# A change to a kernel

A Trainium2 kernel in Tile for eight cores. Each change is traced through the code before it is run; then its result is given, and at the end why.

## The reference

~~~python
import jax, jax.numpy as jnp
from jax import lax
import numpy as np
D_MODEL = 1024
BATCH = 1
SEQ = 2048
DEPTH = 1
CTX_LEN = 256
GRID_W = 64
HG_HEADS = 8
HG_HEAD_DIM = 128
HG_WIDTH = HG_HEADS * HG_HEAD_DIM
CONV_GROUPS = 8
CONV_WIDTH = 1024
CONV_K = 3
MIX_WIDTH = HG_WIDTH + CONV_WIDTH
HG_COLS = 5 * HG_WIDTH
CONV_COLS = 4 * CONV_WIDTH
IN_COLS = HG_COLS + CONV_COLS
CHUNK = 64
EPS = 1e-6
kernel_name = 'hymba_hgrn2_shortconv_prefix_dit'
def rmsnorm(x, w):
    xf = x.astype(jnp.float32)
    y = xf * lax.rsqrt(jnp.mean(xf * xf, axis=-1, keepdims=True) + EPS)
    return (y * w.astype(jnp.float32)).astype(x.dtype)
def to_heads(z):
    b, t, _ = z.shape
    return z.reshape(b, t, HG_HEADS, HG_HEAD_DIM).transpose(0, 2, 1, 3)
def from_heads(z):
    b, h, t, d = z.shape
    return z.transpose(0, 2, 1, 3).reshape(b, t, h * d)
def lower_bound(logits, layer):
    sm = jax.nn.softmax(logits.astype(jnp.float32), axis=0)
    return jnp.cumsum(sm, axis=0)[layer]
def chunk_scan(q, k, v, logf, s0):
    b_, h_, t_, dk = q.shape
    dv = v.shape[-1]
    n = t_ // CHUNK
    split = lambda a: a.reshape(b_, h_, n, CHUNK, a.shape[-1]).transpose(2, 0, 1, 3, 4)
    mask = jnp.tril(jnp.ones((CHUNK, CHUNK), dtype=bool))[:, :, None]
    def step(S, inp):
        qc, kc, vc, gc = inp
        bcum = jnp.cumsum(gc, axis=2)
        diff = bcum[:, :, :, None, :] - bcum[:, :, None, :, :]
        decay = jnp.where(mask, jnp.exp(jnp.where(mask, diff, 0.0)), 0.0)
        attn = jnp.einsum('bhtk,bhsk,bhtsk->bhts', qc, kc, decay)
        o = jnp.einsum('bhts,bhsv->bhtv', attn, vc) + jnp.einsum('bhtk,bhkv->bhtv', qc * jnp.exp(bcum), S)
        b_last = bcum[:, :, -1, :]
        S_new = jnp.exp(b_last)[..., None] * S + jnp.einsum(
            'bhsk,bhsv->bhkv', kc * jnp.exp(b_last[:, :, None, :] - bcum), vc)
        return S_new, o
    s_fin, os_ = lax.scan(step, s0, (split(q), split(k), split(v), split(logf)))
    o = os_.transpose(1, 2, 0, 3, 4).reshape(b_, h_, t_, dv)
    return o, s_fin
def bidir_scan(q, k_f, k_b, v, g_f, g_b, s_f, s_b):
    flip = lambda a: jnp.flip(a, axis=2)
    o_f, sf = chunk_scan(q, k_f, v, g_f, s_f)
    o_b, sb = chunk_scan(flip(q), flip(k_b), flip(v), flip(g_b), s_b)
    return o_f + flip(o_b), sf, sb
def hgrn_prep(p_hg, lb_f, lb_b):
    q, i, zf, zb = [p_hg[..., j * HG_WIDTH:(j + 1) * HG_WIDTH].astype(jnp.float32) for j in range(4)]
    f_f = lb_f + (1.0 - lb_f) * jax.nn.sigmoid(zf)
    f_b = lb_b + (1.0 - lb_b) * jax.nn.sigmoid(zb)
    return (to_heads(q), to_heads(i), to_heads(1.0 - f_f), to_heads(jnp.log(f_f)),
            to_heads(1.0 - f_b), to_heads(jnp.log(f_b)))
def hgrn_out(o, gate, onorm_w, dtype):
    o = o * lax.rsqrt(jnp.mean(o * o, axis=-1, keepdims=True) + EPS) * onorm_w.astype(jnp.float32)
    return from_heads(o).astype(dtype) * jax.nn.silu(gate)
def conv3(u, w):
    pad = [(0, 0)] * (u.ndim - 2) + [(1, 1), (0, 0)]
    up = jnp.pad(u, pad)
    return w[0] * up[..., :-2, :] + w[1] * up[..., 1:-1, :] + w[2] * up[..., 2:, :]
def conv_branch(p_cv, w, grid):
    h, bg, cg, gate = [p_cv[..., j * CONV_WIDTH:(j + 1) * CONV_WIDTH] for j in range(4)]
    u = cg * h
    if grid:
        b_, t_, ch = u.shape
        rows = t_ // GRID_W
        v = conv3(u.reshape(b_, rows, GRID_W, ch), w).reshape(b_, t_, ch)
    else:
        v = conv3(u, w)
    return bg * v * jax.nn.silu(gate)
def setup_float32(seed: int = 0) -> dict:
    key = jax.random.key(0)
    ks = jax.random.split(key, 13)
    f32 = jnp.float32
    x = jax.random.normal(ks[0], (BATCH, SEQ, D_MODEL), f32)
    c = jax.random.normal(ks[1], (BATCH, D_MODEL), f32)
    ctx = jax.random.normal(ks[2], (BATCH, CTX_LEN, D_MODEL), f32)
    c_ctx = jax.random.normal(ks[3], (D_MODEL,), f32)
    norm_w = 1.0 + 0.02 * jax.random.normal(ks[4], (DEPTH, D_MODEL), f32)
    w_ada = 0.5 * D_MODEL ** -0.5 * jax.random.normal(ks[5], (DEPTH, D_MODEL, 3 * D_MODEL), f32)
    b_ada = 0.02 * jax.random.normal(ks[6], (DEPTH, 3 * D_MODEL), f32)
    w_in = D_MODEL ** -0.5 * jax.random.normal(ks[7], (DEPTH, D_MODEL, IN_COLS), f32)
    hg_lb_logits = 0.1 * jax.random.normal(ks[8], (2, DEPTH + 1, HG_WIDTH), f32)
    hg_onorm_w = 1.0 + 0.02 * jax.random.normal(ks[9], (DEPTH, HG_HEAD_DIM), f32)
    conv_w = CONV_K ** -0.5 * jax.random.normal(ks[10], (DEPTH, CONV_K, CONV_WIDTH), f32)
    w_out = MIX_WIDTH ** -0.5 * jax.random.normal(ks[11], (DEPTH, MIX_WIDTH, D_MODEL), f32)
    final_norm_w = 1.0 + 0.02 * jax.random.normal(ks[12], (D_MODEL,), f32)
    return {'x': x, 'c': c, 'ctx': ctx, 'c_ctx': c_ctx, 'norm_w': norm_w, 'w_ada': w_ada,
            'b_ada': b_ada, 'w_in': w_in, 'hg_lb_logits': hg_lb_logits, 'hg_onorm_w': hg_onorm_w,
            'conv_w': conv_w, 'w_out': w_out, 'final_norm_w': final_norm_w}
def reference_float32(x, c, ctx, c_ctx, norm_w, w_ada, b_ada, w_in, hg_lb_logits, hg_onorm_w,
              conv_w, w_out, final_norm_w):
    xc = ctx
    bsz = x.shape[0]
    for l in range(DEPTH):
        last = l == DEPTH - 1
        shift, scale, gate = jnp.split(jax.nn.silu(c) @ w_ada[l] + b_ada[l], 3, axis=-1)
        shift_c, scale_c, gate_c = jnp.split(jax.nn.silu(c_ctx) @ w_ada[l] + b_ada[l], 3, axis=-1)
        h = rmsnorm(x, norm_w[l]) * (1.0 + scale[:, None]) + shift[:, None]
        hc = rmsnorm(xc, norm_w[l]) * (1.0 + scale_c) + shift_c
        p = h @ w_in[l]
        pc = hc @ (w_in[l, :, :HG_COLS] if last else w_in[l])
        lb_f = lower_bound(hg_lb_logits[0], l)
        lb_b = lower_bound(hg_lb_logits[1], l)
        qc, vc, kcf, gcf, kcb, gcb = hgrn_prep(pc[..., :HG_COLS], lb_f, lb_b)
        s0 = jnp.zeros((bsz, HG_HEADS, HG_HEAD_DIM, HG_HEAD_DIM), jnp.float32)
        oc, s_f, s_b = bidir_scan(qc, kcf, kcb, vc, gcf, gcb, s0, s0)
        q, v, kf, gf, kb, gb = hgrn_prep(p[..., :HG_COLS], lb_f, lb_b)
        o, _, _ = bidir_scan(q, kf, kb, v, gf, gb, s_f, s_b)
        y_hg = hgrn_out(o, p[..., 4 * HG_WIDTH:HG_COLS], hg_onorm_w[l], x.dtype)
        y_cv = conv_branch(p[..., HG_COLS:], conv_w[l], grid=True)
        y = jnp.concatenate([y_hg, y_cv], axis=-1) @ w_out[l]
        if not last:
            yc_hg = hgrn_out(oc, pc[..., 4 * HG_WIDTH:HG_COLS], hg_onorm_w[l], xc.dtype)
            yc_cv = conv_branch(pc[..., HG_COLS:], conv_w[l], grid=False)
            yc = jnp.concatenate([yc_hg, yc_cv], axis=-1) @ w_out[l]
            xc = xc + gate_c * yc
        x = x + gate[:, None] * y
    return rmsnorm(x, final_norm_w)
_drawn_inputs = setup_float32
def setup_float32(seed=0):
    import zlib
    import numpy as np
    out = dict(_drawn_inputs(seed))
    spreads = {}
    factors = {'ctx': 64.0,
     'c_ctx': 64.0,
     'norm_w': 6.53,
     'b_ada': 2.905,
     'hg_lb_logits': 33.684,
     'hg_onorm_w': 64.0,
     'final_norm_w': 8.357}
    for name, (base, spread) in spreads.items():
        noise = np.random.default_rng([zlib.crc32(name.encode()), seed]).standard_normal(out[name].shape)
        drawn = base * np.exp(spread * noise) if base else spread * noise
        out[name] = __import__('jax').numpy.asarray(drawn.astype(out[name].dtype))
    for name, factor in factors.items():
        out[name] = (out[name] * factor).astype(out[name].dtype)
    return out
def setup_inputs():
    return {k: jnp.asarray(v).astype(jnp.bfloat16) for k, v in setup_float32(0).items()}
def reference(**inputs):
    out = reference_float32(**{k: v.astype(jnp.float32) for k, v in inputs.items()})
    return jax.tree.map(lambda v: v.astype(jnp.bfloat16), out)
~~~

## The kernel

This version passes the check below.

~~~python
from concourse import mybir
import concourse.bass as bass
from concourse.masks import make_identity
from concourse.libnrt import (
    PhysicalAddress,
    get_dma_mask_from_physical,
    logical_to_physical_core_id,
)
BF = mybir.dt.bfloat16
F32 = mybir.dt.float32
I32 = mybir.dt.int32
U16 = mybir.dt.uint16
A = mybir.AluOpType
AF = mybir.ActivationFunctionType
EPS = 1e-6
MESH = ("core_a", "core_b", "hbm")
GROUPS = [list(range(8))]
def input_shard_spec():
    return {
        "w_ada": (None, None, MESH),
        "b_ada": (None, MESH),
        "hg_lb_logits": (None, None, MESH),
        "conv_w": (None, None, MESH),
    }
def kernel(tc, ins, outs):
    nc = tc.nc
    out = outs[0]
    V, G, S, PE, SY = nc.vector, nc.gpsimd, nc.scalar, nc.tensor, nc.sync
    pid = SY.partition_id()
    with (
        tc.sbuf_pool(name="cst", bufs=1) as cst,
        tc.sbuf_pool(name="wk", bufs=1) as wk,
        tc.psum_pool(name="psum", bufs=2) as pp,
    ):
        def bank(tag, name, dt=F32, n=512):
            return pp.tile([128, n], dt, name=name, tag=tag)
        S.preload_act_table_set("silu_and_others")
        crow = cst.tile([16, 128], BF, name="crow")
        rows = cst.tile([19, 128], BF, name="rows")
        S.dma_start(out=crow[0:8, :], in_=ins["c"][0].rearrange("(k p) -> k p", p=128))
        SY.dma_start(out=crow[8:16, :], in_=ins["c_ctx"][:].rearrange("(k p) -> k p", p=128))
        wada = cst.tile([128, 8, 384], BF, name="wada", tag="ycv0")
        S.dma_start(out=wada[:], in_=ins["w_ada"][0].rearrange("(k p) c -> p k c", p=128))
        SY.dma_start(out=rows[16:19, :], in_=ins["b_ada"][0].rearrange("(k p) -> k p", p=128))
        G.dma_start(out=rows[0:8, :], in_=ins["norm_w"][0].rearrange("(k p) -> k p", p=128))
        G.dma_start(out=rows[8:12, :], in_=ins["hg_lb_logits"][:, :, :].rearrange("a b p -> (a b) p"))
        G.dma_start(out=rows[12:15, :], in_=ins["conv_w"][0])
        G.dma_start(out=rows[15:16, :], in_=ins["hg_onorm_w"][:, :])
        xo = [cst.tile([128, 1024], BF, name=f"xo{h}") for h in range(2)]
        xc = cst.tile([32, 1024], BF, name="xc", tag="xc")
        for h in range(2):
            for gg in range(2):
                SY.dma_start(out=xo[h][64 * gg:64 * gg + 64, :],
                             in_=ins["x"][0, bass.ds(pid * 64 + 512 * (2 * h + gg), 64), :])
        SY.dma_start(out=xc[:], in_=ins["ctx"][0, bass.ds(pid * 32, 32), :])
        W = [cst.tile([128, 8, 128], BF, name=f"W{j}", tag=f"W{j}") for j in range(9)]
        wv = ins["w_in"][0].rearrange("(k p) (j c) -> p j k c", p=128, j=9)
        wo = [None] + [cst.tile([128, 4, 1024], BF, name=f"wo{q_}") for q_ in range(1, 4)]
        def load_w(j, after=None):
            if after is not None:
                V.tensor_copy(out=W[j][0:1, 0, 0:1], in_=after)
            return SY.dma_start(out=W[j][:], in_=wv[:, j, :, bass.ds(pid * 128, 128)])
        load_w(2)
        ident = cst.tile([128, 128], BF, name="ident")
        make_identity(nc, ident[:])
        ones = cst.tile([128, 128], BF, name="ones")
        V.memset(ones[:], 1.0)
        mhalf = cst.tile([128, 4], F32, name="mhalf")
        V.memset(mhalf[:], -0.5)
        ip = cst.tile([128, 32], I32, name="ip")
        it = cst.tile([128, 32], I32, name="it")
        G.iota(ip[:], pattern=[[0, 32]], base=0, channel_multiplier=1)
        G.iota(it[:], pattern=[[1, 32]], base=0, channel_multiplier=0)
        V.tensor_scalar(out=ip[:], in0=ip[:], scalar1=31, scalar2=None, op0=A.bitwise_and)
        V.tensor_tensor(out=ip[:], in0=ip[:], in1=it[:], op=A.bitwise_xor)
        masks = cst.tile([128, 5, 32], U16, name="masks")
        for l in range(5):
            V.tensor_scalar(out=masks[:, l, :], in0=ip[:], scalar1=float(1 << l), scalar2=None, op0=A.is_ge)
        startup = tc.manual_schedule(engines={mybir.EngineType.PE, mybir.EngineType.Activation, mybir.EngineType.DVE})
        startup.__enter__()
        pc0 = bank("tp", "pc0", BF, 1024)
        PE.transpose(pc0[:, 0:16], crow[:, :], ident[0:16, 0:16])
        sc = cst.tile([128, 2, 8], BF, name="sc")
        S.activation(out=sc[:].rearrange("p a k -> p (a k)"), in_=pc0[:, 0:16], func=AF.Silu)
        pada = bank("tp", "pada")
        for b in range(3):
            for k in range(8):
                PE.matmul(pada[:, 2 * b:2 * b + 2], lhsT=wada[:, k, b * 128:(b + 1) * 128],
                          rhs=sc[:, :, k], start=(k == 0), stop=(k == 7))
        pcol = bank("lv", "pcol", BF, 1024)
        PE.transpose(pcol[:, 0:19], rows[:, :], ident[0:19, 0:19])
        cols = cst.tile([128, 35], F32, name="cols")
        V.tensor_copy(out=cols[:, 16:35], in_=pcol[:, 0:19])
        ada1 = cst.tile([128, 3, 2], F32, name="ada1")
        ada = cst.tile([128, 8, 6], F32, name="ada")
        V.tensor_tensor(out=ada1[:], in0=pada[:, 0:6].rearrange("p (b v) -> p b v", b=3),
                        in1=cols[:, 32:35].unsqueeze(2).broadcast_to([128, 3, 2]), op=A.add)
        load_w(3, ada1[0:1, 0, 0:1])
        hT = [cst.tile([128, 8, 512 if g < 4 else 256], BF, name=f"hT{g}", tag=f"hT{g}") for g in range(5)]
        acc = tc.collective(replica_groups=GROUPS, shared_outs=[ada[:]] + [t[:] for t in hT], sems=6)
        cc = acc.__enter__()
        inc = cc.remote_dma_broadcast_einops(
            ada[:], ada1[:].rearrange("p b v -> p (b v)"), remote_sem=cc.sems[5], repeat="R p f -> S p R f")
        cc.wait_inc(cc.sems[5], inc, acquire=[ada[:]])
        ssq = cst.tile([128, 3], F32, name="ssq")
        rr = cst.tile([128, 3], F32, name="rr")
        junk = cst.tile([128, 1024], BF, name="junk")
        hs = [cst.tile([128, 8, 2, 64], BF, name=f"hs{h}", tag=f"hs{h}") for h in range(2)] + [cst.tile([128, 8, 32], BF, name="hs2")]
        def stats(h):
            n = 128 if h < 2 else 32
            x = (xo + [xc])[h]
            S.activation(out=junk[0:n, :], in_=x[:], func=AF.Square, accum_out=ssq[0:n, h:h + 1])
            sl = slice(h, h + 1)
            G.tensor_scalar(out=rr[0:n, sl], in0=ssq[0:n, sl], scalar1=1.0 / 1024, scalar2=EPS, op0=A.mult, op1=A.add)
            G.tensor_tensor(out=rr[0:n, sl], in0=rr[0:n, sl], in1=mhalf[0:n, 0:1], op=A.pow)
            dg = wk.tile([128, 128], BF, name="dg", tag="dg", bufs=2)
            V.tensor_scalar(out=dg[0:n, 0:n], in0=ident[0:n, 0:n], scalar1=rr[0:n, sl], scalar2=None, op0=A.mult)
            pts = []
            for b in range(2):
                pt = bank("pj" if h == 0 else "cj" if h == 1 else "tp", f"pt{h}b{b}")
                for k in range(4):
                    PE.matmul(pt[:, k * n:(k + 1) * n], lhsT=x[:, (4 * b + k) * 128:(4 * b + k + 1) * 128],
                              rhs=dg[0:n, 0:n], start=True, stop=True)
                pts.append(pt)
            return pts
        def evac(h, pts):
            n, v = (128, 0) if h < 2 else (32, 1)
            for k in range(8):
                i = pts[k // 4][:, (k % 4) * n:(k % 4 + 1) * n]
                if h < 2:
                    i = i.rearrange("p (g t) -> p g t", g=2)
                    o = hs[h][:, k]
                else:
                    o = hs[h][:, k, :]
                if k % 2 == 0:
                    V.tensor_scalar(out=o, in0=i, scalar1=gs[:, v, k:k + 1],
                                    scalar2=sh[:, v, k:k + 1], op0=A.mult, op1=A.add)
                else:
                    S.activation(out=o, in_=i, func=AF.Identity, scale=gs[:, v, k:k + 1], bias=sh[:, v, k:k + 1])
        def share(g):
            src = hs[g // 2][:, :, g % 2, :] if g < 4 else hs[2][:]
            return cc.remote_dma_broadcast_einops(hT[g][:], src, remote_sem=cc.sems[g], repeat="R p k t -> S p k (R t)")
        def arrive(g, inc):
            cc.wait_inc(cc.sems[g], inc, acquire=[hT[g][:]])
        def proj(j, g, tag):
            n = 512 if g < 4 else 256
            ps = bank(tag, f"pj{j}g{g}")
            for k in range(8):
                PE.matmul(ps[:, 0:n], lhsT=W[j][:, k, :], rhs=hT[g][:, k, :], start=(k == 0), stop=(k == 7))
            return ps
        NCH = (8, 8, 2)
        th, T, T16, K, Q, q, VT = [], [], [], [], [], [], []
        for h in range(3):
            n = NCH[h]
            T.append([cst.tile([128, 2, 128 >> l, n], F32, name=f"T{h}{l}", tag=f"T{n}_{l}", bufs=2 if l == 7 else 1) for l in range(8)])
            th.append([T[h][0][:, d] for d in range(2)])
            T16.append([cst.tile([128, 2, 128 >> l, n], BF, name=f"Tb{h}{l}", tag=f"Tb{n}_{l}") for l in range(7)])
            K.append(cst.tile([128, 2, 128, n], BF, name=f"K{h}"))
            VT.append(cst.tile([128, n, 128], BF, name=f"VT{h}"))
            if h < 2:
                Q.append(cst.tile([128, 2, 128, n], BF, name=f"Q{h}"))
                q.append(cst.tile([128, 128, n], BF, name=f"q{h}", tag="q", bufs=2))
        def place(g):
            return (g // 2, 4 * (g % 2), 4) if g < 4 else (2, 0, 2)
        def zproj(g):
            h, c0, n = place(g)
            for d in range(2):
                ps = proj(2 + d, g, "pj")
                S.activation(out=th[h][d][:, :, c0:c0 + n].rearrange("p t c -> p c t"),
                             in_=ps[:, 0:128 * n].rearrange("p (c t) -> p c t", t=128), func=AF.Tanh, scale=0.5)
                f = th[h][d][:, :, c0:c0 + n]
                S.activation(out=f, in_=f, func=AF.Identity, scale=fb[:, d:d + 1], bias=fa[:, d:d + 1])
        def qproj(g):
            h, c0, n = place(g)
            ps = proj(0, g, "pj")
            S.activation(out=q[h][:, :, c0:c0 + n].rearrange("p t c -> p c t"),
                         in_=ps[:].rearrange("p (c t) -> p c t", t=128), func=AF.Copy)
        def vproj(g):
            h, c0, n = place(g)
            ps = bank("pj", f"pj1g{g}")
            for i in range(n):
                for k in range(8):
                    mm = PE.matmul(ps[:, i * 128:(i + 1) * 128], lhsT=hT[g][:, k, 128 * i:128 * i + 128],
                                   rhs=W[1][:, k, :], start=(k == 0), stop=(k == 7))
            S.activation(out=VT[h][:, c0:c0 + n, :].rearrange("p c v -> p (c v)"), in_=ps[:, 0:128 * n], func=AF.Copy)
            return mm
        def fprep(h):
            for d in range(2):
                V.tensor_scalar(out=K[h][:, d], in0=th[h][d], scalar1=-1.0, scalar2=1.0, op0=A.mult, op1=A.add)
            for l in range(7):
                S.activation(out=T16[h][l][:], in_=T[h][l][:], func=AF.Copy)
                src = T[h][l][:].rearrange("p d (b e) c -> p (d b) e c", e=2)
                node = G.tensor_tensor(out=T[h][l + 1][:].rearrange("p d b c -> p (d b) c"),
                                       in0=src[:, :, 0, :], in1=src[:, :, 1, :], op=A.mult)
            return node
        def scale_blocks(h, l, arr, d, e):
            n, c = NCH[h], 1 << l
            x = arr[:, :, :, :].rearrange("p m (b e i) c -> p m b e i c", e=2, i=c)
            t = T16[h][l][:].rearrange("p d (b e) c -> p d b e c", e=2)
            dT, dA = d
            nb = 64 >> l
            a = x[:, dA, :, e]
            V.tensor_tensor(out=a, in0=a,
                            in1=t[:, dT, :, 1 - e, :].unsqueeze(2).broadcast_to([128, nb, c, n]), op=A.mult)
        def update(h, l):
            scale_blocks(h, l, K[h], (0, 0), 0)
            scale_blocks(h, l, K[h], (1, 1), 1)
            if h < 2:
                scale_blocks(h, l, Q[h], (0, 1), 1)
                scale_blocks(h, l, Q[h], (1, 0), 0)
        def interleaved(arr, l, j, ch):
            c = 1 << l
            full = arr[:]
            pstride = full.ap[0][0]
            off = full.offset + (32 * j) * 8 + ch
            return bass.AP(full.tensor, off, [[pstride, 128], [2 * c * 8, 16 // c], [128 * 8 + c * 8, 2], [8, c]])
        def merged(arr, l):
            c = 1 << l
            full = arr[:]
            x = cst.tile([128, 128, 8], BF, name="X", tag=f"hs{l % 2}")
            S.activation(
                out=x[:].rearrange("p (b e i) c -> p b e (i c)", e=2, i=c), func=AF.Copy,
                in_=bass.AP(full.tensor, full.offset,
                            [[full.ap[0][0], 128], [2 * c * 8, 64 // c], [128 * 8 + c * 8, 2], [1, 8 * c]]))
            return x
        At = []
        def intra(h):
            At.append(cst.tile([128, 8, 128], BF, name=f"At{h}"))
            at = At[h]
            D = wk.tile([128, 8, 32], BF, name="D", tag="D", bufs=2)
            kd = cst.tile([128, 128, 8], BF, name="kd", tag="xc")
            V.tensor_tensor(out=kd[:], in0=K[h][:, 0], in1=K[h][:, 1], op=A.add)
            ps = bank("lv", f"lvd{h}")
            for ch in range(8):
                for j in range(4):
                    b = slice(32 * j, 32 * j + 32)
                    PE.matmul(ps[b, 32 * ch:32 * ch + 32], lhsT=kd[:, b, ch], rhs=q[h][:, b, ch],
                              start=True, stop=True, tile_position=(0, 32 * j))
            S.activation(out=D[:].rearrange("p c t -> p (c t)"), in_=ps[:, 0:256], func=AF.Copy)
            V.tensor_tensor(out=Q[h][:, 1], in0=q[h][:], in1=T16[h][0][:, 0], op=A.mult)
            V.tensor_tensor(out=Q[h][:, 0], in0=q[h][:], in1=T16[h][0][:, 1], op=A.mult)
            for l in range(5):
                ps = bank("lv", f"lv{l}h{h}")
                x = merged(K[h], l)
                for ch in range(8):
                    for j in range(4):
                        PE.matmul(ps[32 * j:32 * j + 32, 32 * ch:32 * ch + 32], lhsT=x[:, 32 * j:32 * j + 32, ch],
                                  rhs=interleaved(Q[h], l, j, ch), start=True, stop=True, tile_position=(0, 32 * j))
                V.copy_predicated(out=D[:], mask=masks[:, l, :].unsqueeze(1).broadcast_to([128, 8, 32]),
                                  data=ps[:, 0:256].rearrange("p (c t) -> p c t", t=32))
                update(h, l)
            for j in range(4):
                b = slice(32 * j, 32 * j + 32)
                V.tensor_copy(out=at[b, :, b], in_=D[b, :, :])
            ps = bank("lv", f"lv5h{h}")
            for ch in range(8):
                for j in range(4):
                    b = slice(32 * j, 32 * j + 32)
                    o = slice(32 * (j ^ 1), 32 * (j ^ 1) + 32)
                    PE.matmul(ps[b, 32 * ch:32 * ch + 32], lhsT=K[h][:, j & 1, b, ch], rhs=Q[h][:, (j & 1) ^ 1, o, ch],
                              start=True, stop=True, tile_position=(0, 32 * j))
            for j in range(4):
                b = slice(32 * j, 32 * j + 32)
                o = slice(32 * (j ^ 1), 32 * (j ^ 1) + 32)
                S.activation(out=at[b, :, o], in_=ps[b, 0:256].rearrange("p (c t) -> p c t", t=32), func=AF.Copy)
            update(h, 5)
            ps = bank("lv", f"lv6h{h}")
            for ch in range(8):
                for j in range(4):
                    b = slice(32 * j, 32 * j + 32)
                    e = j // 2
                    o = slice(64 * (1 - e), 64 * (1 - e) + 64)
                    PE.matmul(ps[b, 64 * ch:64 * ch + 64], lhsT=K[h][:, e, b, ch], rhs=Q[h][:, 1 - e, o, ch],
                              start=True, stop=True, tile_position=(0, 32 * j))
            for e in range(2):
                b = slice(64 * e, 64 * e + 64)
                o = slice(64 * (1 - e), 64 * (1 - e) + 64)
                S.activation(out=at[b, :, o], in_=ps[b, :].rearrange("p (c t) -> p c t", t=64), func=AF.Copy)
            update(h, 6)
        KT = [cst.tile([128, 2, n, 128], BF, name=f"KT{h}", tag=f"KT{n}", bufs=1 if n == 2 else 2) for h, n in enumerate(NCH)]
        def ktrans(h):
            n = NCH[h]
            for d in range(2):
                ps = bank("tp", f"kt{h}{d}", BF, 1024)
                for ch in range(n):
                    PE.transpose(ps[:, ch * 128:(ch + 1) * 128], K[h][:, d, :, ch], ident[:])
                S.activation(out=KT[h][:, d].rearrange("p c k -> p (c k)"), in_=ps[:, 0:128 * n], func=AF.Copy)
        St = [[cst.tile([128, 8, 128], BF, name=f"St{d}{h}") for h in range(2)] for d in range(2)]
        sctx = cst.tile([128, 2, 128], BF, name="sctx")
        def state(d, c):
            return St[d][c // 8][:, c % 8, :]
        def ubank(d, chunks):
            ps = bank(("tp", "pj")[d], f"u{d}c{chunks[0]}")
            for i, c in enumerate(chunks):
                h, ch = (2, c - 16) if c >= 16 else (c // 8, c % 8)
                PE.matmul(ps[:, 128 * i:128 * i + 128], lhsT=KT[h][:, d, ch, :], rhs=VT[h][:, ch, :], start=True, stop=True)
            return ps
        def decay(d, c):
            h, ch = (2, c - 16) if c >= 16 else (c // 8, c % 8)
            return T[h][7][:, d, 0, ch:ch + 1]
        def ctx_states():
            for d in range(2):
                order = ((16, 17), (17, 16))[d]
                ps = ubank(d, order)
                V.tensor_copy(out=sctx[:, d, :], in_=ps[:, 0:128])
                V.scalar_tensor_tensor(out=state(d, 0 if d == 0 else 15), in0=sctx[:, d, :], scalar=decay(d, order[1]),
                                       in1=ps[:, 128:256], op0=A.mult, op1=A.add)
        def chain(plan):
            banks = [ubank(d, ch) for d, ch in plan]
            for i in range(4):
                for (d, ch), ps in zip(plan, banks):
                    c = ch[i]
                    nx = c + 1 if d == 0 else c - 1
                    if 0 <= nx <= 15:
                        V.scalar_tensor_tensor(out=state(d, nx), in0=state(d, c), scalar=decay(d, c),
                                               in1=ps[:, 128 * i:128 * i + 128], op0=A.mult, op1=A.add)
        yhg = [cst.tile([128, 8, 128], BF, name=f"yhg{h}") for h in range(2)]
        ycv = [cst.tile([128, 8, 128], BF, name=f"ycv{h}", tag=f"ycv{h}") for h in range(2)]
        sg = [cst.tile([128, 512], BF, name=f"sg{g}", tag=f"sg{g}") for g in range(4)]
        def slot(y, g):
            return y[g // 2][:, :, 64 * (g % 2):64 * (g % 2) + 64]
        def byrank(a):
            return a.rearrange("p (r i) -> p r i", i=64)
        def outputs(g):
            h, c0 = g // 2, 4 * (g % 2)
            po = bank("lv" if g >= 2 else "pj", f"po{g}")
            for i in range(4):
                ch, c = c0 + i, 4 * g + i
                o = po[:, i * 128:(i + 1) * 128]
                PE.matmul(o, lhsT=VT[h][:, ch, :], rhs=At[h][:, ch, :], start=True, stop=False)
                PE.matmul(o, lhsT=state(0, c), rhs=Q[h][:, 1, :, ch], start=False, stop=False)
                PE.matmul(o, lhsT=state(1, c), rhs=Q[h][:, 0, :, ch], start=False, stop=True)
            sq = wk.tile([128, 512], BF, name="sq", tag="sq", bufs=2)
            S.activation(out=sq[:], in_=po[:], func=AF.Square)
            p2 = bank("tp", f"pss{g}")
            for i in range(4):
                PE.matmul(p2[:, i:i + 1], lhsT=sq[:, 128 * i:128 * i + 128], rhs=ones[:, 0:1], start=True, stop=True)
            r4 = wk.tile([128, 4], F32, name="r4", tag="r4", bufs=2)
            V.tensor_scalar(out=r4[:], in0=p2[:, 0:4], scalar1=1.0 / 128, scalar2=EPS, op0=A.mult, op1=A.add)
            G.tensor_tensor(out=r4[:], in0=r4[:], in1=mhalf[:], op=A.pow)
            pr = bank("lv" if g >= 2 else "pj", f"pr{g}")
            d4 = wk.tile([128, 4, 128], BF, name="d4", tag="d4", bufs=1)
            for i in range(4):
                V.tensor_scalar(out=d4[:, i, :], in0=ident[:], scalar1=r4[:, i:i + 1], scalar2=None, op0=A.mult)
            PE.matmul(pr[:], lhsT=ones[:], rhs=d4[:].rearrange("p i t -> p (i t)"), start=True, stop=True)
            rs_ = wk.tile([128, 512], BF, name="rs_", tag="sq", bufs=2)
            S.activation(out=rs_[:], in_=pr[:], func=AF.Copy)
            y1 = wk.tile([128, 512], BF, name="y1", tag="y1", bufs=1)
            V.scalar_tensor_tensor(out=y1[:], in0=po[:], scalar=cols[:, 31:32], in1=rs_[:], op0=A.mult, op1=A.mult)
            V.tensor_tensor(out=slot(yhg, g), in0=byrank(y1[:]), in1=byrank(sg[g][:]), op=A.mult)
        up = [cst.tile([128, 8, 66], BF, name=f"up{i}") for i in range(2)]
        for u in up:
            V.memset(u[:, :, 0:1], 0.0)
            V.memset(u[:, :, 65:66], 0.0)
        def conv(g):
            ps = proj(7, g, "cj")
            cg = wk.tile([128, 512], BF, name="cg", tag="cg", bufs=2)
            S.activation(out=cg[:], in_=ps[:], func=AF.Copy)
            ps = proj(5, g, "cj")
            u = up[g % 2]
            V.tensor_tensor(out=u[:, :, 1:65], in0=ps[:].rearrange("p (r w) -> p r w", w=64),
                            in1=cg[:].rearrange("p (r w) -> p r w", w=64), op=A.mult)
            a = [wk.tile([128, 8, 64], BF, name=f"cva{t}", tag=f"cva{t}", bufs=1) for t in range(3)]
            for t in range(3):
                V.tensor_scalar(out=a[t][:], in0=u[:, :, t:t + 64], scalar1=cols[:, 28 + t:29 + t], scalar2=None, op0=A.mult)
            V.tensor_tensor(out=a[0][:], in0=a[0][:], in1=a[1][:], op=A.add)
            V.tensor_tensor(out=a[0][:], in0=a[0][:], in1=a[2][:], op=A.add)
            ps = proj(8, g, "cj")
            sl = wk.tile([128, 512], BF, name="sl", tag="sl", bufs=2)
            S.activation(out=sl[:], in_=ps[:], func=AF.Silu)
            ps = proj(6, g, "cj")
            bv = wk.tile([128, 512], BF, name="bv", tag="bv", bufs=2)
            V.tensor_tensor(out=bv[:], in0=ps[:], in1=a[0][:].rearrange("p r w -> p (r w)"), op=A.mult)
            V.tensor_tensor(out=slot(ycv, g), in0=byrank(bv[:]), in1=byrank(sl[:]), op=A.mult)
        def gate(g):
            ps = proj(4, g, "cj")
            return S.activation(out=sg[g][:], in_=ps[:], func=AF.Silu)
        yar = [[cst.tile([128, 8, 128], BF, name=f"yar{b}{h}", tag=f"W{2 * b + h}") for h in range(2)] for b in range(2)]
        def a2a(b, h):
            sem = ycc.sems[2 * b + h]
            n = ycc.remote_dma_broadcast_einops(yar[b][h][:], (yhg, ycv)[b][h][:], remote_sem=sem,
                                                rearrange="R p S f -> S p R f")
            ycc.wait_inc(sem, n, acquire=[yar[b][h][:]])
        p0 = stats(0)
        p1 = stats(1)
        p2 = stats(2)
        warm = bank("lv", "warm")
        for _ in range(10):
            PE.matmul(warm[:, 0:128], lhsT=ones[:], rhs=ones[:], start=True, stop=True)
        adav = ada[:].rearrange("p r (b v) -> p v (r b)", v=2)
        gs = cst.tile([128, 2, 8], F32, name="gs")
        sh = cst.tile([128, 2, 8], F32, name="sh")
        for v in range(2):
            V.scalar_tensor_tensor(out=gs[:, v, :], in0=adav[:, v, 8:16], scalar=1.0,
                                   in1=cols[:, 16:24], op0=A.add, op1=A.mult)
            V.tensor_copy(out=sh[:, v, :], in_=adav[:, v, 0:8])
        fa = cst.tile([128, 2], F32, name="fa")
        fb = cst.tile([128, 2], F32, name="fb")
        dl = cst.tile([128, 2], F32, name="dl")
        lg = cols[:, 24:28].rearrange("p (a b) -> p a b", b=2)
        V.tensor_tensor(out=dl[:], in0=lg[:, :, 0], in1=lg[:, :, 1], op=A.subtract)
        S.activation(out=dl[:], in_=dl[:], func=AF.Tanh, scale=0.5)
        V.tensor_scalar(out=fb[:], in0=dl[:], scalar1=-0.25, scalar2=0.25, op0=A.mult, op1=A.add)
        V.tensor_scalar(out=fa[:], in0=dl[:], scalar1=0.25, scalar2=0.75, op0=A.mult, op1=A.add)
        evac(0, p0)
        i0, i1 = share(0), share(1)
        load_w(0, hs[0][0:1, 7, 0, 0:1])
        load_w(1, hs[0][0:1, 7, 0, 0:1])
        for _ in range(36):
            PE.matmul(warm[:, 0:128], lhsT=ones[:], rhs=hs[0][:, 7].rearrange("p g t -> p (g t)"), start=True, stop=True)
        evac(1, p1)
        evac(2, p2)
        i2, i3, i4 = share(2), share(3), share(4)
        startup.__exit__(None, None, None)
        for j in (4, 7, 5, 8, 6):
            wl = load_w(j, hs[2][0:1, 7, 0:1])
        fnw = cst.tile([128, 1024], BF, name="fnw")
        with tc.issue_after(wl.ins):
          for q_ in (2, 3, 1):
            SY.dma_start(out=wo[q_][:], in_=ins["w_out"][0, 512 * q_:512 * q_ + 512].rearrange("(k p) c -> p k c", p=128))
          SY.dma_start(out=fnw[:], in_=ins["final_norm_w"][:].unsqueeze(0).broadcast_to([128, 1024]))
        for g, i in enumerate((i0, i1, i2, i3, i4)):
            arrive(g, i)
        acc.__exit__(None, None, None)
        def halfproj(h):
            for p in (zproj, qproj, vproj):
                p(2 * h)
                mm = p(2 * h + 1)
            return mm
        mm0 = halfproj(0)
        tree0 = fprep(0)
        intra(0)
        halfproj(1)
        zproj(4)
        vproj(4)
        tree1 = fprep(1)
        intra(1)
        gbc = cst.tile([128, 1024], BF, name="gbc")
        for hh in range(2):
            pg = bank("tp", f"pg{hh}")
            for i in range(4):
                dgf = wk.tile([128, 128], BF, name="dgf", tag="dgf", bufs=2)
                V.tensor_scalar(out=dgf[:], in0=ident[:], scalar1=adav[:, 0, 16 + 4 * hh + i:17 + 4 * hh + i],
                                scalar2=None, op0=A.mult)
                with tc.issue_after(mm0.ins):
                    PE.matmul(pg[:, i * 128:(i + 1) * 128], lhsT=ones[:], rhs=dgf[:], start=True, stop=True)
            S.activation(out=gbc[:, 512 * hh:512 * hh + 512], in_=pg[:], func=AF.Copy)
        tree2 = fprep(2)
        for l in range(7):
            update(2, l)
        ktrans(2)
        ctx_states()
        ktrans(0)
        chain([(0, (0, 1, 2, 3))])
        chain([(0, (4, 5, 6, 7))])
        for g in (2, 3, 0, 1):
            last = gate(g)
        ktrans(1)
        chain([(1, (15, 14, 13, 12)), (0, (8, 9, 10, 11))])
        chain([(1, (11, 10, 9, 8)), (0, (12, 13, 14, 15))])
        ybl = tc.collective(replica_groups=GROUPS, shared_outs=[t[:] for y in yar for t in y], sems=4)
        ycc = ybl.__enter__()
        for g in (2, 3):
            outputs(g)
        a2a(0, 1)
        chain([(1, (7, 6, 5, 4))])
        chain([(1, (3, 2, 1, 0))])
        for g in (1, 0):
            outputs(g)
        a2a(0, 0)
        wo[0] = cst.tile([128, 4, 1024], BF, name="wo0", tag="T8_0")
        SY.dma_start(out=wo[0][:], in_=ins["w_out"][0, 0:512].rearrange("(k p) c -> p k c", p=128))
        for q_ in (2, 3, 1, 0):
            with tc.issue_after((tree0 if q_ == 2 else tree2).ins):
                for k in range(4):
                    G.tensor_tensor(out=wo[q_][:, k, :], in0=wo[q_][:, k, :], in1=gbc[:], op=A.mult)
        for g in (2, 3, 0, 1):
            conv(g)
            if g % 2:
                a2a(1, g // 2)
        ybl.__exit__(None, None, None)
        fin = [[cst.tile([128, 8, 512], BF, name=f"fin{h}{c}", tag=f"hT{2 * h + c}") for c in range(2)] for h in range(2)]
        with tc.collective(replica_groups=GROUPS, shared_outs=[fin[h][c][:] for h in range(2) for c in range(2)], sems=4) as fcc:
            for h in (1, 0):
                pc = [bank("lv" if h else "tp", f"pc{h}{c}") for c in range(2)]
                s2 = wk.tile([128, 4], F32, name="s2", tag="s2", bufs=2)
                for b in (1, 0):
                    for c in range(2):
                        cs = slice(512 * c, 512 * c + 512)
                        if b:
                            PE.matmul(pc[c][:], lhsT=ident[:], rhs=xo[h][:, cs], start=True, stop=False)
                        for r in range(8):
                            PE.matmul(pc[c][:], lhsT=yar[b][h][:, r, :], rhs=wo[2 * b + r // 4][:, r % 4, cs],
                                      start=False, stop=(b == 0 and r == 7))
                for c in range(2):
                    S.activation(out=junk[:, 512 * c:512 * c + 512], in_=pc[c][:], func=AF.Square, accum_out=s2[:, c:c + 1])
                    if c == 0:
                        V.tensor_scalar(out=s2[:, 2:3], in0=s2[:, 0:1], scalar1=1.0 / 1024, scalar2=EPS, op0=A.mult, op1=A.add)
                V.tensor_scalar(out=s2[:, 3:4], in0=s2[:, 1:2], scalar1=1.0 / 1024, scalar2=s2[:, 2:3], op0=A.mult, op1=A.add)
                G.tensor_tensor(out=s2[:, 3:4], in0=s2[:, 3:4], in1=mhalf[:, 0:1], op=A.pow)
                for c in range(2):
                    cs = slice(512 * c, 512 * c + 512)
                    fo = cst.tile([128, 512], BF, name=f"fo{h}{c}", tag=f"sg{2 * h + c}")
                    V.scalar_tensor_tensor(out=fo[:], in0=pc[c][:], scalar=s2[:, 3:4], in1=fnw[:, cs], op0=A.mult, op1=A.mult)
                    r_ = fcc.sems[2 * h + c]
                    for arm in tc.SwitchCoreId([mybir.EngineType.Pool], n=128):
                        r = arm.logical % 8
                        base = arm.logical - r
                        t = logical_to_physical_core_id(base)
                        pa = PhysicalAddress.from_phys(t)
                        m = get_dma_mask_from_physical(int(arm) % 128, t)
                        fcc.remote_dma(fin[h][c][:, r, :], fo[:], remote_sem=r_, pid=pa.pnc, routing_id=pa.rid,
                                      dma_engine_mask=m)
                        if r == 0 and c == 1:
                            tot = sum(bin(get_dma_mask_from_physical(logical_to_physical_core_id(base + s), t)).count("1")
                                      for s in range(8))
                            for cc_ in range(2):
                                fcc.wait_inc(fcc.sems[2 * h + cc_], tot, acquire=[fin[h][cc_][:]])
                with tc.If(pid == 0):
                    for c in range(2):
                        for gg in range(2):
                            SY.dma_start(out=out[0, 512 * (2 * h + gg):512 * (2 * h + gg) + 512,
                                                 512 * c:512 * c + 512].rearrange("(r i) c -> i r c", i=64),
                                         in_=fin[h][c][64 * gg:64 * gg + 64, :, :])
~~~

## The check

Each version is built for the chip and then run in the instruction-level simulator with its race detector on. The run must end, and the outputs must be finite and agree with the reference within bounds. A version can fail by a data race, a semaphore race, a deadlock, NaN or inf, wrong values, a read of memory that it has not written, or a refusal by the build. The simulator fills memory that was never written with NaN and refuses most reads of bytes that still belong to an earlier tile. Tile gives a tile its slot at its first write; tiles of one tag take their slots in the order in which the code first writes them, while other ready work may be reordered; a deadlock over slots is found when the kernel is built.

## Change 1, to the kernel above

~~~diff
--- before.py
+++ after.py
@@ -56,6 +56,9 @@
         W = [cst.tile([128, 8, 128], BF, name=f"W{j}", tag=f"W{j}") for j in range(9)]
         wv = ins["w_in"][0].rearrange("(k p) (j c) -> p j k c", p=128, j=9)
         wo = [None] + [cst.tile([128, 4, 1024], BF, name=f"wo{q_}") for q_ in range(1, 4)]
+        wos = cst.tile([128, 3, 4, 128], BF, name="wos", tag="KT8", bufs=2)
+        wos0 = cst.tile([128, 4, 128], BF, name="wos0")
+        woc = ins["w_out"][0].rearrange("(q k p) c -> p q k c", p=128, k=4)
         def load_w(j, after=None):
             if after is not None:
                 V.tensor_copy(out=W[j][0:1, 0, 0:1], in_=after)
@@ -97,7 +100,7 @@
                         in1=cols[:, 32:35].unsqueeze(2).broadcast_to([128, 3, 2]), op=A.add)
         load_w(3, ada1[0:1, 0, 0:1])
         hT = [cst.tile([128, 8, 512 if g < 4 else 256], BF, name=f"hT{g}", tag=f"hT{g}") for g in range(5)]
-        acc = tc.collective(replica_groups=GROUPS, shared_outs=[ada[:]] + [t[:] for t in hT], sems=6)
+        acc = tc.collective(replica_groups=GROUPS, shared_outs=[ada[:]] + [t[:] for t in hT + wo[1:]], sems=9)
         cc = acc.__enter__()
         inc = cc.remote_dma_broadcast_einops(
             ada[:], ada1[:].rearrange("p b v -> p (b v)"), remote_sem=cc.sems[5], repeat="R p f -> S p R f")
@@ -132,7 +135,7 @@
                     o = hs[h][:, k]
                 else:
                     o = hs[h][:, k, :]
-                if k % 2 == 0:
+                if k < 4:
                     V.tensor_scalar(out=o, in0=i, scalar1=gs[:, v, k:k + 1],
                                     scalar2=sh[:, v, k:k + 1], op0=A.mult, op1=A.add)
                 else:
@@ -415,12 +418,27 @@
         for j in (4, 7, 5, 8, 6):
             wl = load_w(j, hs[2][0:1, 7, 0:1])
         fnw = cst.tile([128, 1024], BF, name="fnw")
+        V.tensor_copy(out=wos0[0:1, 0, 0:1], in_=hs[2][0:1, 7, 0:1])
+        V.tensor_copy(out=wos[0:1, 0, 0, 0:1], in_=hs[2][0:1, 7, 0:1])
+        for q_ in range(4):
+            SY.dma_start(out=wos[:, q_ - 1] if q_ else wos0[:], in_=woc[:, q_, :, bass.ds(pid * 128, 128)])
+        dgf = wk.tile([128, 128], BF, name="dgf")
+        V.tensor_scalar(out=dgf[:], in0=ident[:], scalar1=ada1[:, 2, 0:1], scalar2=None, op0=A.mult)
+        gbc = cst.tile([128, 128], BF, name="gbc")
+        pg = bank("tp", "pg")
+        PE.matmul(pg[:, 0:128], lhsT=ones[:], rhs=dgf[:], start=True, stop=True)
+        S.activation(out=gbc[:], in_=pg[:, 0:128], func=AF.Copy)
+        V.tensor_tensor(out=wos[:].rearrange("p q k c -> p (q k) c"), in0=wos[:].rearrange("p q k c -> p (q k) c"),
+                        in1=gbc[:].unsqueeze(1).broadcast_to([128, 12, 128]), op=A.mult)
+        V.tensor_tensor(out=wos0[:], in0=wos0[:], in1=gbc[:].unsqueeze(1).broadcast_to([128, 4, 128]), op=A.mult)
         with tc.issue_after(wl.ins):
-          for q_ in (2, 3, 1):
-            SY.dma_start(out=wo[q_][:], in_=ins["w_out"][0, 512 * q_:512 * q_ + 512].rearrange("(k p) c -> p k c", p=128))
           SY.dma_start(out=fnw[:], in_=ins["final_norm_w"][:].unsqueeze(0).broadcast_to([128, 1024]))
         for g, i in enumerate((i0, i1, i2, i3, i4)):
             arrive(g, i)
+        iw = [cc.remote_dma_broadcast_einops(wo[q_][:], wos[:, q_ - 1], remote_sem=cc.sems[5 + q_],
+                                             repeat="R p k c -> S p k (R c)") for q_ in (1, 2, 3)]
+        for q_ in (1, 2, 3):
+            cc.wait_inc(cc.sems[5 + q_], iw[q_ - 1], acquire=[wo[q_][:]])
         acc.__exit__(None, None, None)
         def halfproj(h):
             for p in (zproj, qproj, vproj):
@@ -435,16 +453,6 @@
         vproj(4)
         tree1 = fprep(1)
         intra(1)
-        gbc = cst.tile([128, 1024], BF, name="gbc")
-        for hh in range(2):
-            pg = bank("tp", f"pg{hh}")
-            for i in range(4):
-                dgf = wk.tile([128, 128], BF, name="dgf", tag="dgf", bufs=2)
-                V.tensor_scalar(out=dgf[:], in0=ident[:], scalar1=adav[:, 0, 16 + 4 * hh + i:17 + 4 * hh + i],
-                                scalar2=None, op0=A.mult)
-                with tc.issue_after(mm0.ins):
-                    PE.matmul(pg[:, i * 128:(i + 1) * 128], lhsT=ones[:], rhs=dgf[:], start=True, stop=True)
-            S.activation(out=gbc[:, 512 * hh:512 * hh + 512], in_=pg[:], func=AF.Copy)
         tree2 = fprep(2)
         for l in range(7):
             update(2, l)
@@ -458,8 +466,11 @@
         ktrans(1)
         chain([(1, (15, 14, 13, 12)), (0, (8, 9, 10, 11))])
         chain([(1, (11, 10, 9, 8)), (0, (12, 13, 14, 15))])
-        ybl = tc.collective(replica_groups=GROUPS, shared_outs=[t[:] for y in yar for t in y], sems=4)
+        wo[0] = cst.tile([128, 4, 1024], BF, name="wo0", tag="T8_0")
+        ybl = tc.collective(replica_groups=GROUPS, shared_outs=[t[:] for y in yar for t in y] + [wo[0][:]], sems=5)
         ycc = ybl.__enter__()
+        iw0 = ycc.remote_dma_broadcast_einops(wo[0][:], wos0[:], remote_sem=ycc.sems[4], repeat="R p k c -> S p k (R c)")
+        ycc.wait_inc(ycc.sems[4], iw0, acquire=[wo[0][:]])
         for g in (2, 3):
             outputs(g)
         a2a(0, 1)
@@ -468,12 +479,6 @@
         for g in (1, 0):
             outputs(g)
         a2a(0, 0)
-        wo[0] = cst.tile([128, 4, 1024], BF, name="wo0", tag="T8_0")
-        SY.dma_start(out=wo[0][:], in_=ins["w_out"][0, 0:512].rearrange("(k p) c -> p k c", p=128))
-        for q_ in (2, 3, 1, 0):
-            with tc.issue_after((tree0 if q_ == 2 else tree2).ins):
-                for k in range(4):
-                    G.tensor_tensor(out=wo[q_][:, k, :], in0=wo[q_][:, k, :], in1=gbc[:], op=A.mult)
         for g in (2, 3, 0, 1):
             conv(g)
             if g % 2:
~~~

### Trace

1. Hunks in order.
 - Hunk 1 adds `wos` [128,3,4,128] BF (tag `KT8`, bufs 2), `wos0` [128,4,128] BF, and the view `woc` of `w_out`.
 - Hunk 2 adds `wo[1:]` to the shared outputs of `acc` and raises sems from 6 to 9.
 - Hunk 3 splits `evac` by `k < 4` instead of parity.
 - Hunk 4 loads a 128-column slice of `w_out` per core, builds a 128-wide `gbc` from `ada1[:, 2, 0:1]`, scales `wos` and `wos0`, drops the full `wo` loads, broadcasts `wos` into every core's `wo[1..3]`, and waits on sems 6, 7, 8.
 - Hunk 5 removes the 1024-wide `gbc` built from `adav` blocks 16 to 23.
 - Hunk 6 makes `wo[0]` (tag `T8_0`) a shared output of `ybl`, sems 5, and broadcasts `wos0` into it with a wait on sem 4.
 - Hunk 7 removes the late load of `wo[0]` and the sixteen GpSimd multiplies.

2. Tag `KT8`. First writes run in the order `wos` (one-element copy, then DMAs), `KT[0]` at `ktrans(0)`, `KT[1]` at `ktrans(1)`. `wos` takes 3*4*128*2 = 3072 bytes of a slot sized by KT at 2*8*128*2 = 4096. With two slots, `KT[0]` takes the other one and `KT[1]` must wait for `wos` to be released. Can that release depend on `ktrans(1)`? The last readers of `wos` are the three broadcasts inside `acc`. They need the slice load, the gate scaling and the peers' `wo` tiles, and none of those needs KT. No slot cycle exists.

3. Space. `wos0` adds 1024 bytes. `gbc` falls from 2048 to 256, and `dgf` in `wk` falls from two buffers of 256 to one. The net is a decrease of 1024 bytes, so space closes.

4. Slice load. `woc[:, q_, :, bass.ds(pid * 128, 128)]` has shape [128,4,128]. `wos[:, q_ - 1]` for q_ = 1, 2, 3 gives slots 0, 1, 2, and `wos0[:]` serves q_ = 0; every destination is [128,4,128]. Row q*512 + k*128 + p of `w_out` lands at partition p, block k, which matches the old `(k p) c -> p k c` load of rows 512q onward. The last column read on rank 7 is 896 + 127 = 1023, in bounds. The seed element written by VectorE in `wos` and `wos0` is overwritten by the tracked DMA, so every byte is written before the in-place multiply.

5. New arithmetic operands. `dgf` is a VectorE product of `ident` and a [128,1] fp32 scalar. `pg` is a "tp" bank with 128 fp32 columns written by one matmul with start and stop, then read by ScalarE. `ones.T @ diag(g)` puts g[c] in column c on every partition, so `gbc[p, c]` = g[c]. The multiplies take `wos` viewed as [128,12,128] against a broadcast [128,12,128], and `wos0` as [128,4,128], all in SBUF and BF on VectorE, which is legal. Earlier "tp" tiles (`pc0`, `pada`, `pt2b0`, `pt2b1`) have all had their readers written before `pg`, so its slot comes free.

6. Broadcast into `wo[1..3]`. The source [128,4,128] under `R p k c -> S p k (R c)` gives [128,4,8*128] = [128,4,1024], the shape of `wo[q_]`. Rank R fills columns 128R to 128R+127. Sems 5 + q_ are 6, 7, 8; sem 5 is `ada`, 0 to 4 are `hT`, and sems=9 covers 0 to 8. Each sem has one counted broadcast and one wait, so no wait can be met by another tile's increments. The final matmuls read `wo[1..3]` after `acquire`.

7. Broadcast into `wo[0]`. `T8_0` holds `T00`, then `T10`, then `wo[0]`. The readers of `T10` are in `fprep(1)` (the `K` scaling, the `T16` copy, the level-0 product), all written before `ybl` is entered; `decay` reads `T[h][7]`, another tag. Could the sem 4 wait, coming before `outputs(2)`, hang? Each peer's send needs `wos0`, already scaled in the startup part, and free shared tiles: `yar` on W0 to W3 and `T8_0`. W0 to W3 serve the q, v and z projections, all earlier. Nothing awaited comes from `outputs`, so it does not close a cycle. Sems 0 to 3 remain for `a2a`, and 4 is within sems=5.

8. `evac`. For k = 0..3 both the bank `pts[0]` and VectorE are fixed; for k = 4..7 it is `pts[1]` and ScalarE. All eight blocks are still written once, with the same `gs` and `sh`. The Trainium skill's PSUM page warns of two engines in one bank at once; this split gives each bank one reading engine. It closes clean.

9. Removed blocks. The old loads of `wo` and the GpSimd scaling go together, and their replacement scales before sending. `mm0`, `tree0` and `tree2` become unused names, which harms nothing. `gbc` has no other reader.

10. Is `ada1[:, 2, 0:1]` the gate for the columns this rank scales? The spec gives `"w_ada": (None, None, MESH)`: 3072 columns over eight ranks are 384 per rank, and the load `w_ada` into `wada` [128,8,384] agrees. So `ada1[:, b, :]` on rank r is global block 3r + b. The kept view `ada[:].rearrange("p r (b v) -> p v (r b)")` confirms this: shift is read at blocks 0:8, scale at 8:16, and the removed code read the gate at `16 + 4 * hh + i`, blocks 16 to 23. Output columns 128r to 128r+127 therefore need block 16 + r.

11. Running that by rank. Rank 0 uses block 2, a shift block, where 16 is needed. Rank 1 uses block 5 (shift), needed 17. Rank 2 uses 8 (scale), needed 18. Rank 3 uses 11 (scale), needed 19. Rank 4 uses 14 (scale), needed 20. Rank 5 uses 17, a gate block but of columns 128 to 255, needed 21. Rank 6 uses 20, needed 22. Rank 7 uses 23 = 16 + 7, correct. The equation 3r + 2 = 16 + r holds only for r = 7. `input_shard_spec` is not in the diff, so no re-sharding rescues it.

12. Does the error survive to the output? The final sum is `xo` plus `yar` times the scaled `wo`; the reference is x + gate*y. With `hg_onorm_w` scaled by 64, y has entries of tens, while gate, shift and scale entries are independent draws of a few tenths. The gate*y term outweighs x, so seven eighths of the columns carry an unrelated multiplier and often the wrong sign. The row statistic of the final norm is built from these columns too, so the last 128 columns also suffer some error. All factors are finite, so no NaN arises.

13. Weighing. The slot reuse, sems, shapes, initialisation and order of the new transfers all hold on the printed lines. The one fault found is certain on every schedule: each rank scales its `w_out` columns with local ada block 3r + 2 rather than block 16 + r. The build and run are expected to finish without a race, and the comparison with the reference is forecast to fail on finite values.

Verdict before the run: it gives wrong values (chance of passing: 3 in 100).

### Result

The version gave wrong values.

~~~text
AssertionError: relative error 1.276886e+00 > 2e-2
assert 1.2768862975467292 < 0.02
~~~

## Trying a fix

Step 10 of the trace found this fault, and step 11 lists it by rank: `ada1[:, 2, 0:1]` is block 3r + 2, not gate block 16 + r. The finite 1.276886 against 0.02 fits seven wrong multipliers of eight. The repair must pick column 16 + pid of the gathered `adav`.

~~~diff
--- before.py
+++ after.py
@@ -424,5 +424,9 @@
             SY.dma_start(out=wos[:, q_ - 1] if q_ else wos0[:], in_=woc[:, q_, :, bass.ds(pid * 128, 128)])
         dgf = wk.tile([128, 128], BF, name="dgf")
-        V.tensor_scalar(out=dgf[:], in0=ident[:], scalar1=ada1[:, 2, 0:1], scalar2=None, op0=A.mult)
+        gall = cst.tile([128, 8], F32, name="gall")
+        V.tensor_copy(out=gall[:], in_=adav[:, 0, 16:24])
+        gcol = cst.tile([128, 1], F32, name="gcol")
+        SY.dma_start(out=gcol[:], in_=gall[:, bass.ds(pid, 1)])
+        V.tensor_scalar(out=dgf[:], in0=ident[:], scalar1=gcol[:, 0:1], scalar2=None, op0=A.mult)
         gbc = cst.tile([128, 128], BF, name="gbc")
         pg = bank("tp", "pg")
~~~

`gall` holds gate blocks 16 to 23, and the DMA copies column pid, so rank r scales its slice with block 16 + r. The wait for `ada` rests on peers' early sends only, so no cycle forms. The two tiles take a few dozen bytes of the 1024 freed. The new risk is an SBUF source with a runtime column offset, which no printed line uses; the shapes [128,1] agree. That risk is moderate. Chance of passing: 84 in 100.

The patched version passed the check.

The run confirms that picking column `pid` of the gathered gates cures the fault, and that a runtime column offset on an SBUF source is accepted there. The patched version was not run on a chip. All of the change but the local gate operand stays. The scaling now needs the gathered `ada` and one small DMA, where the local `ada1` needed neither. A `tc.SwitchCoreId` arm copying the column is another place to mend, untried.

## Why change 1 failed

The rule that decides it comes from the code: `input_shard_spec` cuts all 3072 columns of `w_ada` by rank before the split into shift, scale and gate, so a local block is no fixed third of the output. Before the change, `adav[:, 0, 16 + 4 * hh + i:...]` read the gathered tile by global block on every core, which protected these lines. A chip computes the same product with the same wrong operand, so it would be harmed too; not run there.

The trace in hindsight. Steps 10 and 11 decided it, and the recount holds: ranks 0 to 7 use blocks 2, 5, 8, 11, 14, 17, 20, 23.

Step 3's count holds: `wos0` adds 1024 bytes, `gbc` falls by 1792, `dgf` by 256, and `wos` costs nothing because it fits in a slot of `KT8`; 1792 + 256 - 1024 = 1024.

Step 12's "y has entries of tens" is too low: `norm_w` at 6.53 makes the projections several units wide, so 64 times a silu of them is often in the hundreds, and the conv branch multiplies three such projections and a silu of a fourth. The slip only strengthens its conclusion that gate*y outweighs x. Its "a few tenths" for gate, shift and scale was an estimate; the large measured error settles only that the fault reaches the output.

Step 7 is loose in two places that leave its conclusion standing. `T10` is also read in place by the second activation of `zproj(2)` and `zproj(3)`, which come before `fprep(1)`. The scaling of `wos0` is written after `startup.__exit__`, though before `ybl`. Its doubt about a hang also takes `wait_inc` for a wait that stops an engine: the call only announces the count, and this core's later uses of `wo[0]` wait for it.

The failing run reached the comparison, and the patched version passed with the new transfers in place, so the hang doubts of steps 2 and 7 came about in neither.

To carry over. When a full-width scaling is replaced by per-core slices, write the global block index of each local operand as a function of the rank and compare it with the index of the slice it multiplies; the two must agree for every rank, and one rank that agrees, as rank 7 does here, proves nothing.
